# A change to a kernel

A Trainium2 kernel in raw Bass. Each change is traced through the code before it is run; then its result is given, and at the end why.

## The inputs

From the reference program:

~~~python
D_MODEL = 1024
BATCH = 1
SEQ = 256
DEPTH = 2
DN_HEADS = 4
DN_HEAD_DIM = 128
DN_WIDTH = DN_HEADS * DN_HEAD_DIM
DN_CONV = 4
DN_CHUNK = 64
SWA_HEADS = 8
SWA_HEAD_DIM = 64
SWA_WIDTH = SWA_HEADS * SWA_HEAD_DIM
DILATED_CONFIGS = ((128, 1), (512, 4), (2048, 16))
ATTN_BLOCK = 128
ROPE_THETA = 500000.0
ROPE_DIM = SWA_HEAD_DIM // 4
D_MIX = DN_WIDTH + SWA_WIDTH
IN_SPLITS = (3 * DN_WIDTH, DN_WIDTH, DN_HEADS, DN_HEADS, SWA_WIDTH, SWA_WIDTH, SWA_WIDTH)
IN_WIDTH = sum(IN_SPLITS)
D_FF = 2816
FFN_CONV = 3
NORM_EPS = 1e-6
DEPTH_2 = 1
HEAD_DIM = D_MODEL // 16
GLA_HEADS = 4
GLA_DK = HEAD_DIM // 2
GLA_DV = HEAD_DIM
GLA_GATE_RANK = 16
GLA_GATE_TAU = 16.0
GLA_CHUNK = 64
CONV_CH = 4 * HEAD_DIM
CONV_GROUPS = 4
CONV_WIDTH = 31
DIFF_HEADS = 4
DIFF_D = HEAD_DIM
Q_BLOCK = 128
D_MIX_2 = GLA_HEADS * GLA_DV + CONV_CH + DIFF_HEADS * 2 * DIFF_D
N_IN = sum(IN_SPLITS_2)
N_GROUPS = 4
EXPERTS_PER_GROUP = 4
N_EXPERTS = N_GROUPS * EXPERTS_PER_GROUP
TOP_K = 2
def setup_inputs(seed=0):
    out = dict(first_inputs(seed))
    for name, value in second_inputs(seed + 1).items():
        if name != "x":
            out[name + "_2"] = value
    return out
def setup_inputs(seed=0):
    import zlib
    import numpy as np
    out = dict(_drawn_inputs(seed))
    spreads = {}
    factors = {'post_ffn_norm': 2.752,
     'mix_norm_g_2': 5.645,
     'gla_gate_b_2': 8.0,
     'gla_norm_g_2': 42.7,
     'conv_b_2': 29.059,
     'conv_norm_g_2': 200.0,
     'conv_norm_b_2': 200.0,
     'diff_qnorm_g_2': 8.0,
     'diff_knorm_g_2': 8.0,
     'diff_lq2_2': 8.0,
     'diff_lk2_2': 8.0,
     'diff_subln_g_2': 153.756,
     'ffn_norm_g_2': 16.119,
     'router_group_b_2': 109.532,
     'router_expert_b_2': 135.128}
    for name, (base, spread) in spreads.items():
        noise = np.random.default_rng([zlib.crc32(name.encode()), seed]).standard_normal(out[name].shape)
        drawn = base * np.exp(spread * noise) if base else spread * noise
        out[name] = __import__('jax').numpy.asarray(drawn.astype(out[name].dtype))
    for name, factor in factors.items():
        out[name] = (out[name] * factor).astype(out[name].dtype)
    return out
~~~

## The kernel

This version passes the check below. Parts that the changes do not touch are left out, as marked.

~~~python
from contextlib import ExitStack
import concourse.bass as bass
import numpy as np
from concourse import mybir
ALU = mybir.AluOpType
ACT = mybir.ActivationFunctionType
AX_X = mybir.AxisListType.X
F32 = mybir.dt.float32
F32R = mybir.dt.float32r
P = 128
S = 256
NT = S // P
D = 1024
KD = D // P
DEPTH = 2
# ... lines 16 to 18 left out
FF = 2816
NP_FF = FF // P
# ... lines 21 to 25 left out
GH, GDK, GDV, GRANK, GTAU = 4, 32, 64, 16, 16.0
# ... lines 27 to 77 left out
PAIRS = 2
# ... lines 79 to 81 left out
CREDITS = PAIRS
# ... lines 83 to 103 left out
C_COLS, C_W = columns(
# ... lines 105 to 108 left out
A_COLS, A_W = columns(
# ... lines 110 to 119 left out
        self.engine, self.sem, self.start, self.n = engine, sem, start, 0
# ... lines 121 to 129 left out
        self.sem, self.start = sem, start
# ... lines 131 to 143 left out
def block_program(nc, xt, wtiles, etiles, consts, packa, packf, packb, packp, out):
    v, a, pl, t = nc.vector, nc.scalar, nc.gpsimd, nc.tensor
    ctx = ExitStack()
    with ctx:
# ... lines 148 to 158 left out
        def sem(name):
            return ctx.enter_context(nc.semaphore(name))
# ... lines 161 to 165 left out
        def split(name, *shape):
            both = ctx.enter_context(nc.sbuf_tensor(name, [P, 2, *shape], F32R))
            return both, both[:, 0], both[:, 1]
        w_both, w_hi, w_lo = split("w", SLOTS, 1024)
        places["act"] = -(-nc.sbuf_base // 32) * 32
        act_both, act_hi, act_lo = split("act", KD, S)
# ... lines 172 to 179 left out
        ARENA = 23060
        credit = sb("credit", 24)
        region = sb_at("region", ARENA)
        sizes = {"region": ARENA, "h": D * NT, "y": D * NT}
        gid = ctx.enter_context(nc.sbuf_tensor("gid", [P, NG], mybir.dt.int32))
        hid_both, hid_hi, hid_lo = split("hid", 2, S)
        scaled = y[:].rearrange("p k s -> p (k s)").rearrange("p (c d) -> p c d", c=NT)
        gained = sq[:].rearrange("p k s -> p (k s)").rearrange("p (c d) -> p c d", c=NT)
        ar = Arena(region, ARENA)
        qkvc = ar.take(12, S)
        qkvs = ar.take(12, S)
        post_mix, post_ffn = region[:, 0:D], region[:, 2 * D:3 * D]
# ... lines 192 to 223 left out
        glu_v = ar.take(PAIRS, S)
        glu_a = ar.take(PAIRS, S)
        glu_p = ar.take(PAIRS, S)
# ... lines 227 to 334 left out
        psum = ctx.enter_context(nc.psum_tensor("bank", [P, 8, 512], F32))
        bank = [psum[:, i, :] for i in range(8)]
# ... lines 337 to 359 left out
        def pa_(name, i=0, w=1, rows_=slice(0, P)):
            return pa[rows_, A_COLS[name][0] + i:A_COLS[name][0] + i + w]
        def pf_(name, i=0):
            return pf[:, bass.ds(F_COLS[name][0] + i, 1)]
        def pb_(name, i=0, w=1, rows_=slice(0, P)):
            return pb[rows_, B_COLS[name][0] + i:B_COLS[name][0] + i + w]
# ... lines 366 to 370 left out
        tile_done = sem("tile_done")
        dve_chain, pool_chain = sem("dve_chain"), sem("pool_chain")
        pre_sq, pre_std, pre_inv, pre_scaled, pre_turned = (
            sem(f"pre_{n}") for n in ("sq", "std", "inv", "scaled", "turned"))
        sums_done, post_sq, post_part, post_std, post_in = (
            sem(n) for n in ("sums_done", "post_sq", "post_part", "post_std", "post_in"))
        h_ready, h_hi, h_lo = (sem(f"h_{n}") for n in ("ready", "hi", "lo"))
        x_ready = sem("x_ready")
        mix_ready, mix_hi, mix_lo = (sem(f"mix_{n}") for n in ("ready", "hi", "lo"))
        conv_ready = sem("conv_ready")
        silu_ready = sem("silu_ready")
        sqk_ready = sem("sqk_ready")
        proj_evac = sem("proj_evac")
# ... lines 384 to 402 left out
        ffn_free = sem("ffn_free")
        ffn_chain = sem("ffn_chain")
        glu_first = sem("glu_first")
        glu_ready, gelu_done, hid_done = sem("glu_ready"), sem("gelu_done"), sem("hid_done")
        prod_done, hi_done = sem("prod_done"), sem("hi_done")
# ... lines 408 to 411 left out
        dsq_ready, dn_sum, dn_std, dn_inv, dn_row, dn_ready = (sem(f"dn_{n}") for n in ("sq", "sum", "std", "inv", "row", "ready"))
# ... lines 413 to 415 left out
        pr_sub, pr_exp, pr_q, pr_ready = (sem(f"pr_{n}") for n in ("sub", "exp", "q", "ready"))
# ... lines 417 to 467 left out
        def second_tensor(pe, tile_in, product, wblock, project, project_two, project_tokens, token_product, lengths, spread, turn, keep_warm, transpose, scores):
# ... lines 469 to 476 left out
            for u in range(U_WOUT):
# ... lines 478 to 484 left out
                    project_tokens(n, n % SLOTS, u % 2, [bank[u // 2 * 2 % 4 + c] for c in range(NT)])
                elif u == 0:
                    project_two(n, 0, (h_lo, DEPTH * 16))
                elif u > 1:
                    project(n, n % SLOTS, bank[u % 4][:, 0:S])
                if u == 2:
                    pe.wait_ge(h_ready, DEPTH * 16 + KD)
                    for k in range(KD):
                        mm = t.matmul(bank[5][0:GRANK, 0:S], pb_("wglr", k * GRANK, GRANK), h[:, k, :],
                                      start=k == 0, stop=k == KD - 1)
                    mm.then_inc(lr_done, 1)
                if u == 3:
                    pe.wait_ge(lr_ready, 1)
                    t.matmul(bank[5][:, S:2 * S], pb_("gatew", 0, P, slice(0, GRANK)), g_lr[0:GRANK, :],
                             start=True, stop=True).then_inc(lr_done, 1)
# ... lines 500 to 740 left out
        def second_scalar(act, pre_root, pre_hi, softplus, refill_hi):
            def refill(u):
                refill_hi(T2 // SLOTS, u)
            def mix_part(k):
                a.activation(act_hi[:, k, :], mix[:, k, :], ACT.Copy).then_inc(mix_hi, 1)
            act.wait_ge(packb_in, 16)
            def gate(j):
                a.activation(c_sg[:, j, :], bank[(CONV_VALUES[j] + 1) % 4][:, 0:S], ACT.Sigmoid).then_inc(u_evac, 1)
            for u in range(U_WOUT):
                src = bank[u % 4]
                act.wait_ge(tile_done, T2 + u + 1)
                if u < 2:
                    a.activation((g_q, g_k)[u], src[:, 0:S], ACT.Copy, scale=(GDK ** -0.5, 1.0)[u]).then_inc(u_evac, 1)
# ... lines 754 to 760 left out
                elif u < U_DQ:
                    if u % 2:
                        for c in range(NT):
                            a.activation(g_v[:, c, :], bank[(u - 1 + c) % 4][:, 0:S], ACT.Copy).then_inc(u_evac, 1)
                elif u < U_DV:
                    i = u - U_DQ
                    a.activation(d_sq[:, i, :], src[:, 0:S], ACT.Square).then_inc(dsq_ready, 1)
                    a.activation(d_raw[:, i, :], src[:, 0:S], ACT.Copy).then_inc(u_evac, 1)
                elif u % 2:
                    j = (u - U_DV) // 2
                    for c in range(NT):
                        a.activation(d_v[:, c, j * S:(j + 1) * S], bank[(u - 1 + c) % 4][:, 0:S], ACT.Copy).then_inc(u_evac, 1)
                refill(u)
                if u == U_CONV:
                    act.wait_ge(lr_done, 1)
                    a.activation(g_lr[0:GRANK, :], bank[5][0:GRANK, 0:S], ACT.Copy).then_inc(lr_ready, 1)
# ... lines 777 to 798 left out
                if u in (U_SCORES + 1, U_SCORES + 3):
                    for jt, lo, hi in ((0, 1, 9), (0, 9, NGB)) if u == U_SCORES + 1 else ((1, P // GB + 1, NGB),):
                        if u == U_SCORES + 1:
                            src = bank[4 + lo // 9]
                            act.wait_ge(zeroed, 4)
                            act.wait_ge(st_done, 1 + lo // 9)
# ... lines 805 to 807 left out
                        a.activation(g_st[:, :, jt, lo * GB:hi * GB].rearrange("p h (b i) -> p h b i", i=GB),
                                     src[:, 0:(hi - lo) * GH * GB].rearrange("p (b h i) -> p h b i", h=GH, i=GB),
                                     ACT.Copy).then_inc(st_copied, 1)
# ... lines 811 to 818 left out
            a.activation(g_o[:], outs, ACT.Copy).then_inc(go_sq, 1)
# ... lines 820 to 855 left out
            for j in range(2):
                act.wait_ge(cn_ready, j + 1)
                a.activation(mix[:, 2 + j, :], c_y[:, j, :], ACT.Silu, bias=pb_("cnb", j),
                             scale=pb_("cng", j)).then_inc(conv_mix, 1)
# ... lines 860 to 868 left out
            def turned_half(i):
                act.wait_ge(*xt_turned(i + 1))
                a.activation(x_turned[:, 0, i * KD // 2:(i + 1) * KD // 2, :], bank[i][:, :].rearrange("p (k t) -> p k t", t=P),
                             ACT.Copy).then_inc(xt_act.sem, 1)
            def parted_hi(c):
                a.activation(x_parts[:, 0, c, :], x[:, c, :], ACT.Copy).then_inc(xs_hi.sem, 1)
# ... lines 875 to 884 left out
            def gathered_hi(out_, src, k):
                act.wait_ge(*ga_done(k + 1))
                a.activation(out_, src, ACT.Copy, scale=pb_("ffn", k % KD)).then_inc(ga_hi.sem, 1)
            def weight_hi(n):
# ... lines 889 to 891 left out
                a.activation(weight_slot(n)[:, 0], raw_slot(n), ACT.Copy).then_inc(e_hi.sem, 1)
# ... lines 893 to 904 left out
            def hidden_hi(i):
                p, e = STEPS[i]
                for n in range(len(blocks_of(p))):
                    act.wait_ge(*ht_done(hidden_count(i - 1) + n + 1))
                    a.activation(hid_hi[:, hidden_place(i, n), :], bank[2 + n if p == 0 else 1][:, 0:S],
                                 ACT.Copy).then_inc(ex_hi.sem, 1)
            def result_hi(p):
                for n in range(len(blocks_of(p))):
                    for j in range(2):
                        expert_sums_in(act, p, n, j)
                        a.activation(y_parts[y_place(p, n)][:, 0, j * HALF:(j + 1) * HALF], acc_bank(p, n, j),
                                     ACT.Copy).then_inc(y_hi.sem, 1)
            for n in range(len(E_ORDER) + WEIGHTS + 2):
# ... lines 918 to 924 left out
                if n - WEIGHTS + 1 in UP_ENDS:
                    i = UP_ENDS[n - WEIGHTS + 1]
                    silu(i)
                    if i == 0:
                        for k in range(KD):
                            gathered_hi(act_g[:, 0, k, S:PLACES], bank[4 + k % 4][:, 0:PLACES - S], KD + k)
                        for b in range(0, BLOCKS, 2):
                            act.wait_ge(*pt_done(b // 2 + 1))
                            some = min(2, BLOCKS - b)
                            a.activation(pmt[:, b:b + some, :], bank[4 + b // 2][:, 0:some * S].rearrange("p (b s) -> p b s", b=some),
                                         ACT.Copy).then_inc(pt_ready.sem, 1)
# ... lines 936 to 939 left out
        def second_vector(dve, pre_scale, pre_lo, softplus, refill_lo, part_lo):
            def refill(u):
                refill_lo(T2 // SLOTS, u)
            ch = Chain(dve, dve_chain, DEPTH * DVE_LINKS)
            dve.wait_ge(packb_in, 16)
            router = pb[:, B_COLS["wrt"][0]:B_COLS["wrt"][1]].rearrange("p (k n) -> p k n", k=KD)
            v.tensor_tensor(router, router, pb_("ffn", 0, KD).unsqueeze(2).to_broadcast([P, KD, NR]), ALU.mult).then_inc(consts_ready.sem, 1)
            v.tensor_scalar(ngb, pb_("glab"), -1.0, None, ALU.mult).then_inc(ngb_ready, 1)
            lam = pb[0:64, B_COLS["lam"][0]:B_COLS["lam"][0] + 4].rearrange("p (a b) -> p a b", b=2)
            v.tensor_tensor(lam_p[0:64, :], lam[:, :, 0], lam[:, :, 1], ALU.mult).then_inc(lam_ready, 1)
            def conv_value(j):
                dve.wait_ge(zeroed, 2)
                dve.wait_ge(u_evac, evacuated(CONV_VALUES[j] + 1))
# ... lines 953 to 955 left out
            def log_decays():
                r = softplus(2, ch, DEPTH, g_sp, 0, P)
                ch.mark(v.tensor_tensor_scan(r, cc("ones256"), r, 0.0, ALU.mult, ALU.add))
# ... lines 959 to 975 left out
            def query_decays():
                by_block = g_c[:].rearrange("p (b r) -> p b r", r=GB)
                dve.wait_ge(gc_ready, 1)
                v.tensor_tensor(g_qe[:, GB:].rearrange("p (b r) -> p b r", r=GB),
                                by_block[:, 0:NGB - 1, GB - 1].unsqueeze(2).to_broadcast([P, NGB - 1, GB]),
                                by_block[:, 1:NGB, :], ALU.subtract).then_inc(qe_ready, 1)
# ... lines 982 to 1189 left out
            def gathered_lo(out_, src, hi, k):
                dve.wait_ge(*ga_hi(k + 1))
                v.scalar_tensor_tensor(out_, src, pb_("ffn", k % KD), hi.bitcast(F32), ALU.mult, ALU.subtract).then_inc(ga_lo.sem, 1)
            def weight_lo(n):
                dve.wait_ge(*e_hi(n + 1))
                w_ = weight_slot(n)
                v.tensor_tensor(w_[:, 1], raw_slot(n), w_[:, 0].bitcast(F32), ALU.subtract).then_inc(e_lo.sem, 1)
# ... lines 1197 to 1200 left out
            def local_scores():
# ... lines 1202 to 1213 left out
                v.tensor_tensor(r_d, r_l2, r_l1, ALU.subtract).then_inc(r_sub.sem, 1)
            def local_gates():
# ... lines 1216 to 1234 left out
                v.tensor_tensor(r_gi[:, :, 1:1 + NPG], r_t1[:], r_t2[:], ALU.add).then_inc(gi_ready.sem, 1)
# ... lines 1236 to 1242 left out
            def hidden_lo(i):
                p, e = STEPS[i]
                for n in range(len(blocks_of(p))):
                    at_ = hidden_place(i, n)
                    dve.wait_ge(*ex_hi(hidden_count(i - 1) + n + 1))
                    v.tensor_tensor(hid_lo[:, at_, :], bank[2 + n if p == 0 else 1][:, 0:S], hid_hi[:, at_, :].bitcast(F32),
                                    ALU.subtract).then_inc(ex_lo.sem, 1)
            def result_lo(p):
                for n in range(len(blocks_of(p))):
                    for j in range(2):
                        dve.wait_ge(*y_hi(finished(p - 1) + 2 * n + j + 1))
                        y_ = y_parts[y_place(p, n)][:, :, j * HALF:(j + 1) * HALF]
                        v.tensor_tensor(y_[:, 1], acc_bank(p, n, j), y_[:, 0].bitcast(F32), ALU.subtract).then_inc(y_lo.sem, 1)
# ... lines 1256 to 1277 left out
            for j in range(2):
                for c in range(NT):
                    part = slice(j * HALF, (j + 1) * HALF)
                    dve.wait_ge(*sc_done(2 * j + c + 1))
                    v.tensor_tensor(x[:, c, part], x[:, c, part], bank[TOKEN_SUMS + 2 * c + j], ALU.add).then_inc(ex_add.sem, 1)
        def second_pool(pool, rejoin):
            ch = Chain(pool, pool_chain, DEPTH * POOL_LINKS)
            pl.memset(c_z[:, :, 0:CW - 1], 0.0).then_inc(zeroed, 1)
            pl.memset(g_ki[:], 0.0).then_inc(zeroed, 1)
            ch.mark(pl.memset(g_pr[:], 0.0))
            pl.memset(g_st[:], 0.0).then_inc(zeroed, 1)
            def taps(first, end):
                for w in range(first, end):
                    if w == 0:
                        pool.wait_ge(packb_in, 16)
                        pool.wait_ge(cz_ready, 2)
                    else:
                        ch.dep()
                    ch.mark(pl.tensor_tensor(c_tap, c_z[:, 1, w:w + S], pb_("convw", CW + w).to_broadcast([P, S]), ALU.mult))
                    ch.dep()
                    other = c_y[:, 1, :] if w else pb_("convb", 1).to_broadcast([P, S])
                    ins = pl.tensor_tensor(c_y[:, 1, :], c_tap, other, ALU.add)
                    if w == POOL_TAPS[-1] - 1:
                        ins.then_inc(taps_done, 1)
                    else:
                        ch.mark(ins)
            def pairs(other, op):
                for r in range(GB):
                    pr = g_pr[:, r, :].rearrange("p (b j) -> p b j", j=GB)[:, :, 0:r + 1]
                    ins = op(pr, r, other[:].rearrange("p (b j) -> p b j", j=GB)[:, :, 0:r + 1])
                return ins
            def decay(pr, r, b_j):
                b_i = g_b[:].rearrange("p (b r) -> p b r", r=GB)[:, :, r].unsqueeze(2).to_broadcast([P, NGB, r + 1])
                return pl.tensor_tensor(pr, b_i, b_j, ALU.subtract)
            taps(0, POOL_TAPS[0])
            pool.wait_ge(gc_ready, 1)
            pairs(g_b, decay).then_inc(pr_sub, 1)
            taps(POOL_TAPS[0], POOL_TAPS[1])
            pool.wait_ge(pr_q, 1)
            pairs(g_k, lambda pr, r, k_j: pl.tensor_tensor(pr, pr, k_j, ALU.mult)).then_inc(pr_ready, 1)
            taps(POOL_TAPS[1], POOL_TAPS[2])
            pool.wait_ge(mix_lo, DEPTH * KD + KD)
            pl.iota(iota, pattern=[[1, PLACES]], base=1, channel_multiplier=0,
                    allow_small_or_imprecise_dtypes=True).then_inc(iota_ready.sem, 1)
# ... lines 1322 to 1357 left out
        def _(pe):
            def tile_in(n):
                pe.wait_ge(lo_ready, n + 1)
            def product(out_, still, moving, first, last):
                t.matmul(out_, still[:, 0], moving[:, 0], start=first, stop=False)
                t.matmul(out_, still[:, 0], moving[:, 1], start=False, stop=False)
                return t.matmul(out_, still[:, 1], moving[:, 0], start=False, stop=last)
# ... lines 1365 to 1379 left out
            def project_two(n, s, ready):
                for j in range(2):
                    tile_in(n + j)
                for k in range(KD):
                    pe.wait_ge(ready[0], ready[1] + k + 1)
# ... lines 1385 to 1424 left out
            def scores(i, q, k, b):
                lo, j = 64 * (i % 2), i // 2
# ... lines 1427 to 1431 left out
            def layer(l):
                pe.wait_ge(packa_in, l * 16 + 16)
                for n in range(T_WOUT):
# ... lines 1435 to 1438 left out
                    if n == 0:
                        project_two(l * LAYER_TILES, 0, (h_lo, l * 16))
                    elif n == 1:
                        pass
                    elif n < T_BV:
                        project(l * LAYER_TILES + n, n % SLOTS, bank[n % 4][:, 0:S])
                    else:
                        project_tokens(l * LAYER_TILES + n, n % SLOTS, n % 2, [bank[n // 2 * 2 % 4 + c] for c in range(NT)])
                    if n == T_Z - 1:
                        pe.wait_ge(h_ready, l * 16 + KD)
                        for k in range(KD):
                            mm = t.matmul(bank[4][0:64, S:2 * S], pa_("wba", k * 64, 64), h[:, k, :],
                                          start=k == 0, stop=k == KD - 1)
                        mm.then_inc(ba_done, 1)
                    if T_Z <= n < T_BQ:
                        for i in range(2 * (n - T_Z), 2 * (n - T_Z) + 2):
                            pe.wait_ge(sqk_ready, l * 8 + i + 1)
                            mm = lengths(bank[6][:, 2 * i:2 * i + 2], sqk[:, i, :], ones[:, 0:1])
                        if n == T_BQ - 1:
# ... lines 1458 to 1614 left out
                def step(r, k, p, q, up=True, down=True, start=False, stop=False):
                    if up:
                        pe.wait_ge(ffn_free, l * NP_FF + p + 1)
# ... lines 1618 to 1620 left out
                    if down:
                        tile_in(r * SLOTS + k)
                        pe.wait_ge(hid_done, l * NP_FF + p + 1)
                        token_product(LAYER_SUMS, hid_both[:, :, q, :], k % SLOTS, start, stop)
                r0 = l * (LAYER_TILES // SLOTS) + T_UP // SLOTS
                pe.wait_ge(ffn_free, l * NP_FF + 1)
# ... lines 1627 to 1642 left out
        def _(act):
            def make_hi(n, s, loads):
                act.wait_ge(w_in[s], loads * 16)
                a.activation(w_hi[:, s, :], ring[:, s, :], ACT.Copy).then_inc(hi_ready, 1)
# ... lines 1647 to 1653 left out
            def pre_hi(at, gain, banks):
                for k in range(KD):
                    if k < 2:
                        act.wait_ge(pre_turned, at // KD * 2 + k + 1)
                    else:
                        act.wait_ge(h_lo, at + k - 1)
                    a.activation(token_rows(act_hi[:, k, :]), turned(banks, k), ACT.Copy, scale=gain(k)).then_inc(h_hi, 1)
# ... lines 1661 to 1675 left out
            def softplus(step, l, src, bias, scale, sp, lo, hi):
                if step == 0:
                    a.activation(sp[lo:hi, 0, :], src, ACT.Identity, bias=bias, scale=scale).then_inc(sp_act, 1)
                elif step == 1:
                    act.wait_ge(sp_dve, l * 2 + 1)
                    a.activation(sp[lo:hi, 2, :], sp[lo:hi, 1, :], ACT.Exp, scale=-1.0).then_inc(sp_act, 1)
                else:
                    act.wait_ge(sp_dve, l * 2 + 2)
                    a.activation(sp[lo:hi, 4, :], sp[lo:hi, 3, :], ACT.Ln).then_inc(sp_act, 1)
# ... lines 1685 to 1692 left out
            pre_hi(0, lambda k: pa_("pre", k), LAYER_SUMS)
            make_hi(2, 2, 1)
            def layer(l):
# ... lines 1696 to 1702 left out
                        a.activation(sqk[:, n, :], qkvs[:, n, :], ACT.Square).then_inc(sqk_ready, 1)
                for n in range(T_Z):
                    act.wait_ge(tile_done, l * LAYER_TILES + n + 1)
                    a.activation(qkvc[:, n, :], bank[n % 4][:, 0:S], ACT.Copy,
                                 scale=pa_("conv", n * CONV + CONV - 1)).then_inc(conv_first, 1)
                    refill(n)
                    if n >= 1:
                        silu(n - 1)
                for n in range(T_Z, T_WOUT):
                    act.wait_ge(tile_done, l * LAYER_TILES + n + 1)
                    src = bank[n % 4]
                    if n < T_BQ:
                        for z in {T_Z: (0,), T_BQ - 1: (1, 2, 3)}.get(n, ()):
                            a.activation(zs[:, z, :], bank[(T_Z + z) % 4][:, 0:S], ACT.Silu).then_inc(proj_evac, 1)
                    elif n < T_BV:
                        a.activation(raw[:, n - T_BQ, :], src[:, 0:S], ACT.Copy).then_inc(proj_evac, 1)
                    elif n % 2:
                        j = (n - T_BV) // 2
                        for c in range(NT):
                            a.activation(vtok[:, c, j * S:(j + 1) * S], bank[(n - 1 + c) % 4][:, 0:S],
                                         ACT.Copy).then_inc(proj_evac, 1)
                    if n == T_Z:
                        silu(T_Z - 1)
                        act.wait_ge(ba_done, l + 1)
                        softplus(0, l, bank[4][32:36, S:2 * S], pa_("dt", rows_=slice(32, 36)), 1.0, spt, 32, 36)
                    refill(n)
                    if n == T_Z:
                        a.activation(cols[32:36, 1, 0:1], pa_("alog", rows_=slice(32, 36)), ACT.Exp).then_inc(decay_ready, 1)
# ... lines 1731 to 1738 left out
                for i in range(DNH + 1):
                    if i < DNH:
                        act.wait_ge(bc_done, l * 4 + i + 1)
                        a.activation(eg1[:, i, :], bank[i % 2][:, P:S], ACT.Exp)
                        a.activation(bbc[:, i, :], bank[i % 2][:, S:2 * S], ACT.Copy).then_inc(bc_act, 1)
# ... lines 1744 to 1752 left out
                def attend(i):
# ... lines 1754 to 1761 left out
                    if 0 <= j < SWAH:
# ... lines 1763 to 1765 left out
                        a.activation(pt[:, j % 2, :], bank[4][:, 0:3 * P], ACT.Copy).then_inc(att_pt, 1)
                    j = i - 3
                    if j % 2 == 1 and 0 <= j < SWAH:
                        act.wait_ge(att_pv, l * 8 + j + 1)
                        a.activation(mix[:, 4 + j // 2, :], bank[5][:, 0:S], ACT.Copy).then_inc(att_o, 1)
                        a.activation(act_hi[:, 4 + j // 2, :], bank[5][:, 0:S], ACT.Copy).then_inc(att_o, 1)
                for lev in range(1, LEVELS):
                    for g in range(2):
                        act.wait_ge(lev_x, l * 2 * LEVELS + 2 * lev + g + 1)
                        a.activation(xs[:, 4 * g:4 * g + 4, :], bank[6 + g][:, :].rearrange("p (u k) -> p u k", u=4),
                                     ACT.Copy).then_inc(lev_xs, 1)
# ... lines 1777 to 1781 left out
                a.activation(vnew[:, 0], heads(bank[6]), ACT.Copy).then_inc(rec_act, 1)
                attend(LEVELS)
                act.wait_ge(rec_pe, l * 6 + 2)
                a.activation(st1[:], heads(bank[7]), ACT.Copy).then_inc(rec_act, 1)
                act.wait_ge(rec_pe, l * 6 + 3)
                a.activation(ot[:, :, 0:P], heads(bank[0]), ACT.Copy).then_inc(rec_act, 1)
# ... lines 1788 to 1791 left out
                a.activation(vnew[:, 1], heads(bank[7]), ACT.Copy).then_inc(rec_act, 1)
                attend(LEVELS + 3)
                act.wait_ge(rec_pe, l * 6 + 6)
                a.activation(ot[:, :, P:S], heads(bank[6]), ACT.Copy).then_inc(rec_act, 1)
# ... lines 1796 to 1799 left out
                for k in range(DNH):
                    act.wait_ge(mix_ready, l * 4 + k + 1)
                    a.activation(act_hi[:, k, :], mix[:, k, :], ACT.Copy).then_inc(mix_hi, 1)
# ... lines 1803 to 1811 left out
                def step(r, k, p, q, up=True, down=True):
                    if up:
                        act.wait_ge(gelu_done, l * NP_FF + p + 1)
                        act.wait_ge(hid_done, l * NP_FF + p + 1)
                        for w, dst in enumerate((glu_g, glu_v)):
# ... lines 1817 to 1819 left out
                            refill_hi(r, k + w)
                        act.wait_ge(glu_ready, l * NP_FF + p + 1)
                        a.activation(glu_a[:, q, :], glu_g[:, q, :], ACT.Gelu_apprx_tanh).then_inc(gelu_done, 1)
# ... lines 1823 to 1828 stand in the diff
                for p in range(DOWN_LAG, PEEL):
                    step(r0 + (p - 1), 1, p, p % PAIRS)
                with act.Fori(0, GLU_LOOPS) as i:
                    for q in range(PAIRS):
                        step(r0 + i * PAIRS + (q + PEEL - 1), 1, i * PAIRS + (q + PEEL), q)
                for p in range(NP_FF, NP_FF + DOWN_LAG - 1):
                    step(r0 + (NP_FF - 1), 1 + p - NP_FF, p, p % PAIRS, up=False)
# ... lines 1836 to 1840 left out
                pre_hi(l * 16 + 16, lambda k: pa_("pre", k), LAYER_SUMS)
                refill_hi(r0 + (NP_FF - 1), DOWN_LAG)
# ... lines 1843 to 1846 left out
        def _(dve):
            def make_lo(n, s):
                dve.wait_ge(hi_ready, n + 1)
                v.tensor_tensor(w_lo[:, s, :], ring[:, s, :], w_hi[:, s, :].bitcast(F32), ALU.subtract).then_inc(lo_ready, 1)
            def refill_lo(r, k):
                make_lo(r * SLOTS + k + SLOTS, k % SLOTS)
            def part_lo(k, src, hi, made, done):
                dve.wait_ge(hi, made)
                v.tensor_tensor(act_lo[:, k, :], src[:, k, :], act_hi[:, k, :].bitcast(F32), ALU.subtract).then_inc(done, 1)
# ... lines 1856 to 1860 left out
            def pre_lo(at, gain, banks):
                for k in range(KD):
                    dve.wait_ge(h_hi, at + k + 1)
                    v.scalar_tensor_tensor(token_rows(act_lo[:, k, :]), turned(banks, k), gain(k),
                                           token_rows(act_hi[:, k, :]).bitcast(F32), ALU.mult, ALU.subtract).then_inc(h_lo, 1)
# ... lines 1866 to 1870 left out
            def result_add(ch, r, c):
# ... lines 1872 to 1874 left out
                v.scalar_tensor_tensor(x[:, c, :], gained[:, c, :], y_inv[:, c:c + 1], x[:, c, :],
                                       ALU.mult, ALU.add).then_inc(x_ready, 1)
# ... lines 1877 to 1883 left out
            def softplus(step, ch, l, sp, lo, hi):
# ... lines 1885 to 1888 left out
                elif step == 1:
                    dve.wait_ge(sp_act, l * 3 + 2)
                    v.tensor_scalar(u, e, 1.0, None, ALU.add).then_inc(sp_dve, 1)
# ... lines 1892 to 1910 left out
            pre_lo(0, lambda k: pa_("pre", k), LAYER_SUMS)
            make_lo(2, 2)
            def layer(l):
# ... lines 1914 to 1916 left out
                for n in range(T_Z):
                    src, dst = bank[n % 4], qkvc[:, n, :]
                    dve.wait_ge(conv_first, l * 12 + n + 1)
                    for j in range(1, CONV):
                        if j > 1:
                            ch.dep()
                        ins = v.scalar_tensor_tensor(dst[:, j:], src[:, 0:S - j], pa_("conv", n * CONV + CONV - 1 - j),
                                                     dst[:, j:], ALU.mult, ALU.add)
                        if j < CONV - 1:
                            ch.mark(ins)
                    ins.then_inc(conv_ready, 1)
                    refill(n)
                def decays():
                    r = softplus(2, ch, l, spt, 32, 36)
                    dve.wait_ge(decay_ready, l + 1)
                    ch.mark(v.tensor_scalar(r, r, cols[32:36, 1, 0:1], -1.0, ALU.mult, ALU.mult))
                    ch.dep()
                    dve.wait_ge(beta_ready, l + 1)
                    dve.wait_ge(zeroed, 1)
                    for c in range(NT):
                        ins = v.tensor_tensor_scan(rows[32:36, c * P:(c + 1) * P], ones[32:36, :],
                                                   r[:, c * P:(c + 1) * P], 0.0, ALU.mult, ALU.add)
                    ins.then_inc(rows_ready, 1)
                def rotary(j):
# ... lines 1941 to 1944 left out
                    if 1 <= j < 9:
                        dve.wait_ge(rope_used, l * 8 + j)
                        dve.wait_ge(rope_cos, l * 8 + j)
                        v.tensor_tensor(raw[:, j - 1, :], raw[:, j - 1, :], ropet[:, j - 1, :],
                                        ALU.add).then_inc(rope_done, 1)
# ... lines 1950 to 2014 left out
                for lev in range(LEVELS):
                    if lev >= 1:
                        attend(lev - 1)
                    for g in range(2):
# ... lines 2019 to 2021 left out
                        if lev == 0:
# ... lines 2023 to 2026 left out
                            v.tensor_tensor(tinv[:, us, :], eye, t_ps, ALU.subtract).then_inc(tu_ready, 1)
                        else:
# ... lines 2029 to 2032 left out
                            v.tensor_tensor(uinv[:, us, :], uinv[:, us, :], u_ps, ALU.subtract).then_inc(tu_ready, 1)
# ... lines 2034 to 2036 left out
                v.tensor_tensor(resid[:], vb[:].rearrange("p (i c) k -> p i c k", c=NT)[:, :, 1, :],
                                bank[6][:, :].rearrange("p (i k) -> p i k", i=DNH), ALU.subtract).then_inc(rec_dve, 1)
# ... lines 2039 to 2065 left out
                def step(r, k, p, q, up=True, down=True):
                    if up:
                        for w, (dst, done) in enumerate(((glu_g, glu_ready), (glu_v, ffn_free))):
                            src = bank[UP_BANKS[2 * q + w]]
                            dve.wait_ge(glu_first, (l * NP_FF + p) * 2 + w + 1)
                            for j in range(1, FCONV):
                                if j > 1:
                                    dve.wait_ge(ffn_chain, (l * NP_FF + p) * FFN_LINKS + w + 1)
                                ins = v.scalar_tensor_tensor(dst[:, q, j:], src[:, 0:S - j], pf_("conv", p * 6 + w * 3 + 2 - j),
                                                             dst[:, q, j:], ALU.mult, ALU.add)
                                ins.then_inc(ffn_chain if j < FCONV - 1 else done, 1)
                            refill_lo(r, k + w)
                        k = k + 2
                    if down:
                        refill_lo(r, k)
# ... lines 2081 to 2087 stand in the diff
                for p in range(DOWN_LAG, PEEL):
                    step(r0 + (p - 1), 1, p, p % PAIRS)
                with dve.Fori(0, GLU_LOOPS) as i:
                    for q in range(PAIRS):
                        step(r0 + i * PAIRS + (q + PEEL - 1), 1, i * PAIRS + (q + PEEL), q)
                for p in range(NP_FF, NP_FF + DOWN_LAG - 1):
                    step(r0 + (NP_FF - 1), 1 + p - NP_FF, p, p % PAIRS, up=False)
                residual(ch, 2 * l + 1, 2 * l + 2, post_ffn)
                dve.wait_ge(packa_in, l * 16 + 32)
                pre_lo(l * 16 + 16, lambda k: pa_("pre", k), LAYER_SUMS)
                refill_lo(r0 + (NP_FF - 1), DOWN_LAG)
# ... lines 2099 to 2103 left out
        def _(pool):
            pool.dma_start(pa[:], packa[0]).then_inc(packa_in, 16)
            pl.memset(rows[:], 0.0).then_inc(zeroed, 1)
            pool.wait_ge(zeroed, 1)
            for q in range(PAIRS):
                pl.memset(credit[:, 3 * q:3 * q + 1], 0.0).then_inc(hid_done, 1)
                pl.memset(credit[:, 3 * q + 1:3 * q + 2], 0.0).then_inc(ffn_free, 1)
                pl.memset(credit[:, 3 * q + 2:3 * q + 3], 0.0).then_inc(gelu_done, 1)
            def rejoin(i):
                for k in range(KD):
                    pool.wait_ge(h_lo, i * KD + k + 1)
                    pl.tensor_tensor(h[:, k, :], act_hi[:, k, :].bitcast(F32), act_lo[:, k, :].bitcast(F32),
                                     ALU.add).then_inc(h_ready, 1)
            rejoin(0)
            def layer(l):
                ch = Chain(pool, pool_chain, l * POOL_LINKS)
                pool.wait_ge(h_ready, l * 16 + KD)
                pool.dma_start(pf[:], packf[bass.ds(l, 1)].rearrange("o p n -> (o p) n")).then_inc(packf_in, 16)
                pool.wait_ge(masks_in, 16)
                for j in range(8):
                    pool.wait_ge(proj_evac, l * 16 + 4 + j + 1)
                    pool.wait_ge(rope_rot, l * 8 + j + 1)
                    pl.tensor_tensor(raw[:, j, :], raw[:, j, :], cc("cos"), ALU.mult).then_inc(rope_cos, 1)
                for i in range(DNH):
                    pool.wait_ge(bc_act, l * 4 + i + 1)
                    pool.wait_ge(gam_ready, l * 4 + i + 1)
                    pl.tensor_tensor(bp[:, 2 * i:2 * i + 2, :].rearrange("p c k -> p (c k)"), bbc[:, i, :], gam[:, i, :],
                                     ALU.mult).then_inc(gb_ready, 1)
                for lev in range(LEVELS):
# ... lines 2133 to 2135 left out
                    for us in (slice(0, DNH), slice(DNH, 2 * DNH)) if lev == 0 else (slice(0, 2 * DNH),):
                        pool.wait_ge(gram_used, l * 4 + us.stop // NT)
                        pl.tensor_tensor(bl[:, lev % 2, us], bp[:, us],
                                         cc("level", lev, P).unsqueeze(1).to_broadcast([P, us.stop - us.start, P]),
                                         ALU.mult).then_inc(bl_ready, 1)
                    for i in range(DNH) if lev == 1 else ():
                        pool.wait_ge(qk_ready, l * 4 + 4)
                        pl.tensor_tensor(qg[:, i, :], qkn[:, i, P:S], eg1[:, i, :], ALU.mult)
                        ch.mark(pl.tensor_tensor(kbg[:, i, :], qkn[:, 4 + i, P:S], eg1[:, i, :], ALU.mult))
                        ch.dep()
                        pl.tensor_tensor(kbg[:, i, :], kbg[:, i, :], bbc[:, i, P:S], ALU.mult).then_inc(kbg_ready, 1)
                    if lev == 1:
# ... lines 2148 to 2167 stand in the diff
                layer(l)
            second_pool(pool, rejoin)
def shape_constants():
    c = np.zeros((P, C_W), np.float32)
    def put(name, value):
        lo, hi = C_COLS[name]
        value = np.asarray(value, np.float32)
        c[:value.shape[0], lo:hi] = value
# ... lines 2176 to 2215 left out
def kernel(**inputs):
# ... lines 2217 to 2234 left out
    def put(pack, table, name, value):
        lo, hi = table[name]
# ... lines 2237 to 2239 left out
    for l in range(DEPTH):
# ... lines 2241 to 2246 left out
        up = tiles(w["ffn_up"][l])
# ... lines 2248 to 2256 left out
        lo = A_COLS["alog"][0]
        packa[l, 32:32 + DNH, lo] = w["dn_a_log"][l]
        lo = A_COLS["dt"][0]
# ... lines 2260 to 2306 left out
~~~

## The check

Each version is built for the chip and then run in the instruction-level simulator with its race detector on. The run must end, and the outputs must be finite and agree with the reference within bounds. A version can fail by a data race, a semaphore race, a deadlock, NaN or inf, wrong values, a read of memory that it has not written, or a refusal by the build. The simulator fills memory that was never written with NaN and refuses most reads of bytes that still belong to an earlier tile.

## Change 1, to the kernel above

~~~diff
--- before.py
+++ after.py
@@ -1823,6 +1823,9 @@
                         k = k + 2
                     if down:
                         refill_hi(r, k)
+                    if up:
+                        act.wait_ge(prod_done, l * NP_FF + p + 1)
+                        a.activation(hid_hi[:, q, :], glu_p[:, q, :], ACT.Copy).then_inc(hi_done, 1)
                 r0 = l * (LAYER_TILES // SLOTS) + T_UP // SLOTS
                 for p in range(DOWN_LAG):
                     step(r0, 2 * p, p, p % PAIRS, down=False)
@@ -2081,7 +2084,11 @@
                     if up:
                         dve.wait_ge(gelu_done, l * NP_FF + p + 1 + CREDITS)
                         dve.wait_ge(ffn_free, l * NP_FF + p + 1 + CREDITS)
-                        v.tensor_tensor(hid_hi[:, q, :], glu_a[:, q, :], glu_v[:, q, :], ALU.mult).then_inc(hi_done, 1)
+                        v.tensor_tensor(glu_p[:, q, :], glu_a[:, q, :], glu_v[:, q, :], ALU.mult).then_inc(prod_done, 1)
+                        dve.wait_ge(prod_done, l * NP_FF + p + 1)
+                        dve.wait_ge(hi_done, l * NP_FF + p + 1)
+                        v.tensor_tensor(hid_lo[:, q, :], glu_p[:, q, :], hid_hi[:, q, :].bitcast(F32),
+                                        ALU.subtract).then_inc(hid_done, 1)
                 r0 = l * (LAYER_TILES // SLOTS) + T_UP // SLOTS
                 for p in range(DOWN_LAG):
                     step(r0, 2 * p, p, p % PAIRS, down=False)
@@ -2148,20 +2155,8 @@
                         pool.wait_ge(kbg_ready, l * 4 + 4)
                         for i, row in enumerate((post_mix, post_ffn)):
                             pool.dma_start(row, packp[bass.ds(l * 2 + i, 1)].rearrange("o p n -> (o p) n")).then_inc(post_in, 16)
-                def product(p, q):
-                    pool.wait_ge(gelu_done, l * NP_FF + p + 1 + CREDITS)
-                    pool.wait_ge(ffn_free, l * NP_FF + p + 1 + CREDITS)
-                    pool.wait_ge(hid_done, l * NP_FF + p + 1)
-                    pl.tensor_tensor(glu_p[:, q, :], glu_a[:, q, :], glu_v[:, q, :], ALU.mult).then_inc(prod_done, 1)
-                    pool.wait_ge(prod_done, l * NP_FF + p + 1)
-                    pool.wait_ge(hi_done, l * NP_FF + p + 1)
-                    pl.tensor_tensor(hid_lo[:, q, :], glu_p[:, q, :], hid_hi[:, q, :].bitcast(F32),
-                                     ALU.subtract).then_inc(hid_done, 1)
                 rejoin(2 * l + 1)
                 pool.dma_start(pa[:], packa[bass.ds(l + 1, 1)].rearrange("o p n -> (o p) n")).then_inc(packa_in, 16)
-                with pool.Fori(0, NP_FF // PAIRS) as i:
-                    for q in range(PAIRS):
-                        product(i * PAIRS + q, q)
                 rejoin(2 * l + 2)
                 assert ch.n == POOL_LINKS, ("POOL_LINKS", ch.n)
             for l in range(DEPTH):
~~~

### Trace

1. Hunks in order.
 - Scalar `step`: after the down refill, `if up` waits `prod_done` >= l*22+p+1, copies `glu_p[:, q]` to `hid_hi[:, q]` and increments `hi_done`.
 - Vector `step`: the product now goes to `glu_p[:, q]` with `prod_done`. Waits on `prod_done` and `hi_done` follow, then `hid_lo[:, q] = glu_p - hid_hi` with `hid_done`.
 - Pool: `product` and its loop of 11 trips by 2 are removed, with waits on `gelu_done`, `ffn_free`, `hid_done`, `prod_done` and `hi_done`. Both `rejoin` calls and the `packa` DMA stay.

2. Counts. NP_FF = 22, PAIRS = CREDITS = 2. The memsets give `hid_done`, `ffn_free` and `gelu_done` two credits each.
 - In layer 0 at p=0, Vector waits `gelu_done` >= 3 and `ffn_free` >= 3: two credits plus the first gelu and the first value convolution.
 - `prod_done` becomes 1, Scalar's wait for 1 passes, `hi_done` becomes 1, and the subtraction raises `hid_done` to 3.
 - At p=10 the values are 13, 13, 11, 11 and `hid_done` 13. At p=21 they are 24, 24, 22, 22 and 24.
 - Layer 1 at p=0 waits for 25, 25, 23 and 23, which follow on. Each increment exists once per p, as before.

3. Can Scalar and Vector lock each other? In step p Scalar does both first taps, its refills, the gelu, the down refill, then waits `prod_done`. Vector does both convolutions, its refills, then waits `gelu_done`.
 - Every `hi_ready` Vector needs for step p is issued before Scalar's new wait. The gelu needs only `glu_ready`, incremented before the product. Vector's `hi_done` wait needs only the copy that its own product releases. No cycle between the two.

4. Can PE close a cycle? At p=2, `step(r0 + 1, 1, 2, 0)` uses up tiles 4 and 5 and down tile 6 (three slots, from the printed numbering). PE's down wait is `hid_done` >= 3, met by product 0.
 - Tile 6 is the refill of tile 3, made in step 1 before product 1. Step 2's down refill therefore needs nothing from product 2.
 - At p=21 the down wait is 22, met by product 19. The trailing step p=22 waits 23, met by product 20. The last trailing step is left out. The printed waits leave no hang.

5. `glu_a` and `glu_v` at slot q. Scalar overwrites them at p after `hid_done` >= p+1, which is credits plus products 0 to p-2. Subtraction p-2 waited on `prod_done`, so product p-2 had finished reading. For p=2, `hid_done` >= 3 means product 0 finished. Closed.

6. `glu_p` at slot q. Its first reads, Scalar's copy and Vector's subtraction, both wait on `prod_done`, so written bytes exist.
 - Vector does not itself wait `hid_done` before overwriting. Is slot 0 free at p=2? Its `gelu_done` >= 5 includes gelu 2, which Scalar issued after `hid_done` >= 3, hence after subtraction 0; copy 0 was awaited through `hi_done`. Closed transitively.

7. Same-engine read after write on Vector. The Trainium skill's Vector page says the DRAIN does not make this safe without a semaphore. The code waits `prod_done` before the subtraction, and `hi_done` for the cross-engine operand. Both hazards close.

8. `hid_both` against PE. Down step p=2 reads slot 0 while product 2 will fill it.
 - Scalar's copy stands after `refill_hi(r, k)`, and Vector's subtraction after `refill_lo(r, k)` and `hi_done`. The body of `refill_hi`, where a wait for PE's use of the slot would stand, is left out. Nothing in the diff weakens it: the old high write stood after the same Vector refill, which waits on `hi_ready`. The new copy sits behind Scalar's own refill, earlier in that chain. At p=0 and 1 of layer 1 the earlier PE reads belong to layer 0's trailing tiles, and much later tiles have been consumed.

9. `hid_done` now has two incrementing engines, Pool's credits and Vector. Can Vector's first increment overtake a credit? Vector's product 0 needs `gelu_done` >= 3, so both Pool gelu credits are in. The second of these memsets follows the second `hid_done` memset on Pool's queue. The skill calls that queue strict FIFO per core, and completion needs all eight cores. A value of 3 or more can come only from Vector after both credits. Closed.

10. Removed order: Pool's `hid_done` also certified that `rejoin(2l+1)` had finished reading `act_hi` and `act_lo`. Does `pre_hi(l*16+16)` now race with those eight reads?
 - Pool issues the `packa` DMA after that rejoin, and Vector waits `packa_in` >= l*16+32 before `pre_lo`. Scalar's preamble to `pre_hi` (lines 1836 to 1840) is left out, though it reads the new `pa_("pre", k)` gain and must be ordered with that load.
 - Is a DMA issued behind Pool computes a proof of their completion? The GPSIMD page puts descriptor generation on Q7 cores, but does not state that it certifies completion across all eight. Other waits on `h_ready` may stand in omitted lines. This stays the open risk; in time the reads lie a whole feed-forward phase earlier.

11. Reuse of `h`: `rejoin(2l+2)` overwrites what `rejoin(2l+1)` wrote, same partitions, same core for each, no read between them on Pool. Each core serves its share in order, but no wait on `h_ready` stands between the two on Pool, so this order is not shown for the check. The next layer's `pe.wait_ge(h_ready, l * 16 + KD)` covers the later reader.

12. Pool running ahead. After the `packa` DMA it stops in `rejoin(2l+2)` on the next `h_lo` values, which Vector makes after all its FFN steps and the residual. The next `packf` DMA follows that, so `pf` is not overwritten under a reader. `ch.n` is untouched, because `product` marked nothing.

13. Legality and values. All operands are SBUF tiles with the full 128 partitions. Vector writes F32 `glu_p`; Scalar's Copy makes the F32R high part as `make_hi` does; Vector subtracts the bitcast high part. High plus low still splits the same product. No space is added.

14. Weighing. Counts, the `glu_a`, `glu_v` and `glu_p` slot reuse and build constraints close on printed lines. The riskiest access is the later overwrite of `act_hi` against `rejoin(2l+1)`, ordered as far as printed by the `packa` DMA and `packa_in`. For the new accesses it is `glu_p` slot reuse, closed by `gelu_done` behind `hid_done`. The forecast is a pass, with a data race as the main alternative.

Verdict before the run: it passes the check (chance of passing: 69 in 100).

### Result

The version failed with a data race.

~~~text
RaceCondition: Single-core race (core 0)
WRITE(act) without proper synchronization with prior op READ(act) which is Pool instruction #57, but this WRITE is only synchronized with Pool instructions through #56.
Prior Instruction I-10959 :  PL TensorTensor wait:S[h_lo]>=9 out=[dt.float32@h_set:[[2048, 128], [1, 256]]] in=[dt.float32@act_set:[[4096, 128], [1, 256]], dt.float32@act_set+2048:[[4096, 128], [1, 256]]] op=AluOpType.add  update:S[h_ready]++1
Current Instruction I-7163 : ACT Activation wait:S[pre_turned]>=5 out=[dt.float32r@act_set:[[4096, 128], [1, 256]]] in=[dt.float32@bank_set+1024:[[4096, 128], [512, 2], [1, 128]], 0, dt.float32@pa_set:[[571, 128], [1, 1]], 0] func=ActivationFunctionType.Copy  update:S[h_hi]++1
~~~

## Trying a fix

Step 10 found it: Scalar's `pre_hi(16)` write, `pre_turned` >= 5, meets Pool #57, the first read of `rejoin(1)`, `h_lo` >= 9, with Pool known only through #56. Scalar needs that rejoin's completion, `h_ready` >= l*16+16; waiting there also covers `pre_lo` through `h_hi`.

~~~diff
--- before.py
+++ after.py
@@ -1842,4 +1842,5 @@
                     act.wait_ge(x_ready, l * 4 + 2 + c + 1)
                     pre_root(2 * l + 2, c)
+                act.wait_ge(h_ready, l * 16 + 16)
                 pre_hi(l * 16 + 16, lambda k: pa_("pre", k), LAYER_SUMS)
                 refill_hi(r0 + (NP_FF - 1), DOWN_LAG)
~~~

`rejoin(0)` gives 8 and each later rejoin 8, so 16 and 32 are exactly the ends of `rejoin(1)` and `rejoin(3)`. Those need only `h_lo` values made before the feed-forward, so no cycle forms. `rejoin(2l+2)` increments follow the wait through `h_hi` and `h_lo`, which also orders its rewrite of `h`. The remaining risk is another order that Pool's removed `hid_done` supplied in left-out lines; a pass is clearly likelier. Chance of passing: 87 in 100.

The patched version passed the check.

The pass confirms that `h_ready` >= l*16+16 supplies the order that Scalar's write lacked, and that the check finds no second fault behind it; the patched version was not run on a chip. This is a cure, and the change stays whole. One wait covers all eight adds, so the k=0 write also waits for the add of k=7. That gives up only the overlap of these writes with the rejoin's last adds.

## Why change 1 failed

What a semaphore certifies of an engine is completed instructions. In the kernel before the change, Pool's `product` followed `rejoin(2 * l + 1)` and incremented `hid_done`, so Scalar's printed `act.wait_ge(hid_done, l * NP_FF + p + 1)` covered those reads from p=2 on. Vector's increment certifies nothing of them.

The `packa` DMA behind the rejoin is no substitute. The Trainium skill's PSUM page says that the sequencer waits only for earlier instructions to be dispatched, not completed.

On a chip no printed wait orders the pair in the failing version either. The eight adds lie a feed-forward phase earlier, and the printed lines show no use of `h` from this odd rejoin. Harm is unclear, not run.

The trace in hindsight. Step 10 reached the exact pair: "Does `pre_hi(l*16+16)` now race with those eight reads?" It left the question open, and step 14 then counted it as "ordered as far as printed by the `packa` DMA and `packa_in`".

That treated a DMA issued behind compute as if it might show the compute complete. The GPSIMD page that step 10 cited also says that consecutive Pool instructions are no barrier between the Q7 cores. The wait that step 10 cited is Vector's, ahead of `pre_lo`, not Scalar's ahead of the write.

The printed code already pointed to the race, though omitted lines kept it from being a proof. Rejoin 1 raises `h_ready` from 8 to 16, and the only printed waits at 9 or above are for 24 and 40, by Pool or PE. The patched version adds the missing ones, at 16 and 32, on Scalar. "In time the reads lie a whole feed-forward phase earlier" orders nothing.

The counts in steps 2, 4, 5 and 6 hold.

To carry over. When work moves off an engine, list what its removed increments also certified about earlier instructions on that engine, and find for each such read or write a remaining completion increment that reaches the later access that conflicts with it. For earlier compute, the increment of a DMA issued afterwards on the same queue is none, unless the queue first waited for that compute to complete.
